# A change to a kernel

A Trainium2 kernel in raw Bass. Each change is traced through the code before it is run; then its result is given, and at the end why.

## The inputs

From the reference program:

~~~python
D_MODEL = 2048
BATCH = 1
SEQ = 256
DEPTH = 1
MIX_WIDTH = D_MODEL
DIFF_WIDTH = MIX_WIDTH // 2
MLA_WIDTH = MIX_WIDTH - DIFF_WIDTH
DIFF_HEAD_DIM = 64
DIFF_V_DIM = 2 * DIFF_HEAD_DIM
DIFF_HEADS = DIFF_WIDTH // DIFF_V_DIM
DIFF_ROT_DIM = DIFF_HEAD_DIM // 4
ROPE_THETA = 500000.0
LAMBDA_INIT_STD = 0.1
MLA_V_DIM = 128
MLA_HEADS = MLA_WIDTH // MLA_V_DIM
MLA_NOPE_DIM = 128
MLA_ROPE_DIM = 64
MLA_ROPE_THETA = 10000.0
Q_LORA_RANK = D_MODEL // 4
KV_LORA_RANK = D_MODEL // 8
D_FF = 4 * D_MODEL
Q_BLOCK = 128
NORM_EPS = 1e-6
N_MOD = 6
DIFF_Q_COLS = DIFF_HEADS * 2 * DIFF_HEAD_DIM
DIFF_K_COLS = DIFF_HEADS * 2 * DIFF_HEAD_DIM
DIFF_V_COLS = DIFF_HEADS * DIFF_V_DIM
IN_COLS = DIFF_Q_COLS + DIFF_K_COLS + DIFF_V_COLS + Q_LORA_RANK + KV_LORA_RANK + MLA_ROPE_DIM
HEAD_DIM = 64
A_Q_HEADS = 12
A_KV_HEADS = 4
A_GROUP = A_Q_HEADS // A_KV_HEADS
WINDOW = 128
BLOCK = 128
B_HEADS = 12
C_HEADS = 4
C_HEAD_DIM = 128
MEM_TOKENS = 256
N_BRANCHES = 3
EPS = 1e-6
def setup_inputs(seed=0):
    out = dict(first_inputs(seed))
    for name, value in second_inputs(seed + 1).items():
        if name != "x":
            out[name + "_2"] = value
    return out
def setup_inputs(seed=0):
    import zlib
    import numpy as np
    out = dict(_drawn_inputs(seed))
    spreads = {}
    factors = {'g_norm_mix': 8.0,
     'lambda_q1': 46.634,
     'lambda_k1': 64.0,
     'lambda_q2': 8.0,
     'lambda_k2': 8.0,
     'g_diff_sub': 7.286,
     'g_q_a': 8.0,
     'g_kv_a': 8.0,
     'g_norm_ffn': 3.498,
     'g_final': 2.795,
     'norm_gain_2': 7.348,
     'mem_norm_gain_2': 8.0,
     'q_gain_a_2': 8.0,
     'k_gain_a_2': 8.0,
     'sinks_a_2': 64.0,
     'q_gain_b_2': 8.0,
     'k_gain_b_2': 8.0,
     'q_gain_c_2': 8.0,
     'k_gain_c_2': 8.0}
    for name, (base, spread) in spreads.items():
        noise = np.random.default_rng([zlib.crc32(name.encode()), seed]).standard_normal(out[name].shape)
        drawn = base * np.exp(spread * noise) if base else spread * noise
        out[name] = __import__('jax').numpy.asarray(drawn.astype(out[name].dtype))
    for name, factor in factors.items():
        out[name] = (out[name] * factor).astype(out[name].dtype)
    return out
~~~

## The kernel

This version passes the check below. Parts that the changes do not touch are left out, as marked.

~~~python
from collections import deque
from contextlib import ExitStack
import numpy as np
import concourse.bass as bass
from concourse import mybir
F32 = mybir.dt.float32
F32R = mybir.dt.float32r
I32 = mybir.dt.int32
ALU = mybir.AluOpType
ACT = mybir.ActivationFunctionType
AX = mybir.AxisListType.X
P = 128
D = 2048
EPS = 1e-6
LAM0 = 0.8 - 0.6 * float(np.exp(-0.0))
NRAW, NSPLIT = 4, 3
MAGIC = 12582912.0
RSEED = float(0x5F3759DF)
TWO_PI = (6.28125, 1.93500518798828125e-3, 3.0199160510240e-7)
PI_CLAMP = 3.1415925
C_ID, C_ONE, C_U, C_REL, C_MASK, C_INV, C_END = 0, 128, 256, 512, 896, 1280, 1320
V_SHM, V_SCM, V_SHF, V_SCF, V_GM, V_GF, V_N2, V_MN = [16 * i for i in range(8)]
V_C, V_QA, V_KVA, V_SUB, V_QGA, V_KGA, V_QGB, V_KGB, V_QGC, V_KGC, V_GG, V_END = (
    128, 144, 148, 150, 151, 152, 153, 154, 155, 156, 157, 173)
class Queue:
    def __init__(self, sem):
        self.sem, self.n, self.items = sem, 0, []
    def put(self, fn, *waits, mark=True):
        flat = []
        for w in waits:
            flat += w if isinstance(w, list) else [w]
        self.items.append((flat, fn, self.sem if mark else None, 1))
        self.n += mark
        return (self.sem, self.n)
    def dma(self, out, in_, counter, *waits):
        flat = []
        for w in waits:
            flat += w if isinstance(w, list) else [w]
        counter[1] += 16
        self.items.append((flat, lambda e: e.dma_start(out, in_), counter[0], 16))
        return (counter[0], counter[1])
    def tok(self):
        return (self.sem, self.n)
    def run(self, eng):
        seen = {}
        for waits, fn, sem, by in self.items:
            for s, v in waits:
                if v > seen.get(id(s), 0):
                    eng.wait_ge(s, v)
                    seen[id(s)] = v
            ins = fn(eng)
            if sem is not None:
                ins.then_inc(sem, by)
class Bank:
    def __init__(self, ap):
        self.ap, self.free, self.busy = ap, [], False
    def release(self, tokens):
        self.free, self.busy = tokens, False
class Lhs:
    def __init__(self, hi, lo, n):
        self.hi, self.lo, self.ready, self.free = hi, lo, [None] * (n // 2), []
# ... lines 62 to 64 left out
def build(nc, ctx, a, out):
    def sb(name, shape, dt=F32, scope=ctx):
        return scope.enter_context(nc.sbuf_tensor(name, shape, dt))
    def sem(name):
        return ctx.enter_context(nc.semaphore(name))
    PE, AC, DV, PO = (Queue(sem(f"s_{n}")) for n in ("pe", "act", "dve", "pool"))
# ... lines 71 to 73 left out
    rows = [Bank(sb(f"row{i}", [P, 2, 512])) for i in range(3)]
# ... lines 75 to 80 left out
    cst = sb("cst", [P, C_END])
    vec = sb("vec", [P, V_END])
# ... lines 83 to 85 left out
    mv = sb("mv", [P, 2, 512])
    hn_sq = Bank(sb("hn_sq", [P, 1024]))
    trig = sb("trig", [P, 2, 80])
    SQ = [hn_sq]
    rot = [sb(f"rot{i}", [P, 128]) for i in range(4)]
    G = [ctx.enter_context(nc.psum_tensor(f"g{i}", [P, 512], F32)) for i in range(4)]
    gfree = [[], []]
    GB = [Bank(g) for g in G]
    S0, S1, T, O = (Bank(ctx.enter_context(nc.psum_tensor(n, [P, 512], F32))) for n in ("pS0", "pS1", "pT", "pO"))
    SB, TB, OB, SOB = [S0, S1], [T], [O], [S0, S1, O]
    ident = cst[:, C_ID:C_ID + 128]
    ones = cst[:, C_ONE:C_ONE + 128]
    tri = cst[:, C_U:C_U + 256]
    used = [0]
    def sm(n):
        used[0] += n
        assert used[0] <= 640
        return small[:, used[0] - n:used[0]]
# ... lines 104 to 107 left out
    def grab(ring):
        while all(b.busy for b in ring):
            yield
        b = nxt(ring)
        while b.busy:
            b = nxt(ring)
        b.busy = True
        return b
    def grab2(ring):
        while sum(not b.busy for b in ring) < 2:
# ... lines 118 to 127 left out
        while all(b.busy for b in ring):
# ... lines 129 to 146 left out
    raw_sem = [[sem(f"s_raw{i}"), 0] for i in range(NRAW)]
# ... lines 148 to 150 left out
    def load_to(i):
        while state["load"] < min(i, len(plan)):
            j = state["load"]
            kind, src, n, _ = plan[j]
            dst = raw[:, j % NRAW, 0:2 * n].rearrange("p (k n) -> p k n", k=2)
            landed[j] = SP.dma(dst, src.rearrange("(k p) n -> p k n", p=P), raw_sem[j % NRAW], raw_free[j % NRAW])
            state["load"] += 1
# ... lines 158 to 161 left out
        src = raw[:, j % NRAW, 0:2 * n]
# ... lines 163 to 177 left out
    def consume_to(i):
        while state["split"] < min(i, len(plan)):
            consume()
# ... lines 181 to 185 left out
    bg = deque()
    started, counts, t_of = set(), {}, {}
    def pump(n=1, width=2):
        for _ in range(n):
            live = 0
            for g in list(bg):
                if live < width or g in started:
                    started.add(g)
                    live += 1
                    if next(g, "end") == "end":
                        bg.remove(g)
# ... lines 197 to 199 left out
    def drain(width=2):
        while bg:
            pump(1, width)
            spare()
    def mark(name, tok):
        counts[name] = counts.get(name, 0) + 1
        t_of[name] = tok
# ... lines 207 to 209 left out
    def run(u, steps=1, width=2):
        par = state["unit"] % 2
        state["unit"] += 1
        lhs, n, K = u["lhs"], u["n"], u["K"]
        for b in GB[2 * par:2 * par + 2]:
            while b.busy:
                pump(1, 4)
            gfree[par] = gfree[par] + b.free
            b.free = []
        for i, j in enumerate(u["tiles"]):
            consume_to(ahead_of(j))
            s, t_lo = halves[j]
            pair = i + u["k_off"] // 2
            while lhs.ready[pair] is None:
                pump(1, 3)
            for kk in range(2):
                k = 2 * i + kk
                ka = k + u["k_off"]
                h = whi[:, s % NSPLIT, kk * n:kk * n + n]
                l = wlo[:, s % NSPLIT, kk * n:kk * n + n]
                for t in range(2):
                    o = G[2 * par + t][:, 0:n]
                    xh = lhs.hi[:, ka, t * P:t * P + P]
                    xl = lhs.lo[:, ka, t * P:t * P + P]
                    first, last = k == 0, k == K - 1
                    w = [t_lo, lhs.ready[pair]] + (gfree[par] if first else [])
                    PE.put(lambda e, o=o, x=xh, w=h, f=first: e.matmul(o, x, w, start=f, stop=False), w, mark=False)
                    PE.put(lambda e, o=o, x=xh, w=l: e.matmul(o, x, w, start=False, stop=False), mark=False)
                    tok = PE.put(lambda e, o=o, x=xl, w=h, f=last: e.matmul(o, x, w, start=False, stop=f),
                                 mark=kk == 1 and t == 1)
            read[s] = [tok]
            pump(steps, width)
        u["tok"], u["par"] = tok, par
        lhs.free = [tok]
        return par, tok
    nwt = [small[:, 0:32], small[:, 32:64], small[:, 64:96]]
    used[0] = 96
    def rsqrt(ss, n, scale, dst, *waits):
        v, y, t = (x[:, 0:n] for x in nwt)
        k = DV.put(lambda e: e.tensor_scalar(v, ss, scale, EPS, ALU.mult, ALU.add), *waits)
        k = DV.put(lambda e: e.tensor_scalar(y.bitcast(I32), v.bitcast(I32), -0.5, RSEED, ALU.mult, ALU.add), k)
        for i in range(3):
            o = dst if i == 2 else y
            k = DV.put(lambda e: e.tensor_tensor(t, v, y, ALU.mult), k)
            k = DV.put(lambda e: e.tensor_tensor(t, t, y, ALU.mult), k)
            k = DV.put(lambda e: e.tensor_scalar(t, t, -0.5, 1.5, ALU.mult, ALU.add), k)
            k = DV.put(lambda e, o=o: e.tensor_tensor(o, y, t, ALU.mult), k)
        return k
    def split_from(bank, n_k, scales, lhs, k0, tok, extra=()):
        for i in range(n_k):
            src = bank.ap[:, 256 * i:256 * i + 256]
# ... lines 261 to 263 left out
        for i in range(n_k):
            src = bank.ap[:, 256 * i:256 * i + 256]
            hi, lo = lhs.hi[:, k0 + i, :], lhs.lo[:, k0 + i, :]
            tl = DV.put(lambda e, o=lo, s=src, c=scales[i], h=hi: e.scalar_tensor_tensor(
                out=o, in0=s, scalar=c, in1=h.bitcast(F32), op0=ALU.mult, op1=ALU.subtract), th, lhs.free, *extra)
        bank.release([tl])
        lhs.ready[k0 // 2] = tl
    def turn_rows(bank, blocks, *waits):
        for i, src in enumerate(blocks):
            o = bank.ap[:, i * P:i * P + P]
            tok = PE.put(lambda e, o=o, s=src: e.transpose(o, s, ident), *waits, bank.free, mark=i == len(blocks) - 1)
        return tok
# ... lines 276 to 286 stand in the diff
    lhs_q, lhs_kv, lhs_f, lhs_yz, lhs_y = (Lhs(None, None, n) for n in (4, 2, 16, 16, 16))
    def mix(us, adas, first=0):
        built = []
        total = sum((k[1] if isinstance(k, tuple) else k) // 2 for *_, k, _ in us)
# ... lines 291 to 305 left out
    w_mkv, w_in, w_out = a["w_mem_kv_2"][0], a["w_in"][0], a["w_out"][0]
    u_mem = mix([(w_mkv, 0, 512, 16, lhs_mem), (w_mkv, 512, 512, 16, lhs_mem)], parts([0, 4, 1, 5]))
# ... lines 308 to 344 left out
    def gate_plan(j, b):
        u_g[j, b], = mix([(w2, 6156 + D * b + 512 * j, 512, 16, A_)], [])
    for b in range(3):
        gate_plan(0, b)
    for j in range(4):
        for b in range(3):
            if j:
                gate_plan(j, b)
# ... lines 353 to 359 stand in the diff
    ada_done = {}
    silu = sm(16)
    ready_c = {}
    def ada_part(src, t_in, c, k0):
        if k0 == 0:
            accs.append(nxt(acc))
# ... lines 366 to 381 stand in the diff
    def ada_token(c):
        while c not in ada_done:
            ada_reduce(*sums_due.popleft()[1])
        return ada_done[c]
    gate_bias = {}
    def ada_reduce(c, b):
# ... lines 388 to 404 stand in the diff
            t = DV.put(lambda e: e.tensor_tensor(dst, T.ap[:, 0:4], bias, ALU.add), tok, ready_c["vec"])
            if sec % 2:
                gcol = vec[:, (V_GM if sec == 1 else V_GF) + 4 * (c % 4):][:, 0:4]
                tf = DV.put(lambda e: e.scalar_tensor_tensor(out=dst, in0=dst, scalar=1.0, in1=gcol, op0=ALU.add,
                                                             op1=ALU.mult), t)
                ada_done[c] = tf
            else:
# ... lines 412 to 418 stand in the diff
        c = [sem(f"s_ld{len(misc)}"), 0]
# ... lines 420 to 444 stand in the diff
    k1 = DV.put(lambda e: e.scalar_tensor_tensor(out=ec, in0=ec, scalar=1.0, in1=cc, op0=ALU.add, op1=ALU.mult), k1)
    ready_c["silu"] = DV.put(lambda e: e.tensor_scalar(silu, ec, 0.5, None, ALU.mult), k1)
    k = DV.put(lambda e: e.tensor_scalar(vec[:, V_SUB:V_SUB + 1], vec[:, V_SUB:V_SUB + 1], 1.0 - LAM0, None,
                                         ALU.mult), k)
    k = DV.put(lambda e: e.tensor_scalar(vec[:, V_QGA:V_QGA + 1], vec[:, V_QGA:V_QGA + 1], 0.125, None, ALU.mult), k)
    k = DV.put(lambda e: e.tensor_scalar(vec[:, V_QGB:V_QGB + 1], vec[:, V_QGB:V_QGB + 1], 0.125, None, ALU.mult), k)
    k = DV.put(lambda e: e.tensor_tensor(vec[:, V_GG:V_GG + 16], vec[:, V_GG:V_GG + 16], vec[:, V_N2:V_N2 + 16],
# ... lines 452 to 530 stand in the diff
        n = 2 * segs
        ss, rr = st.ap[:, 0:n], st.ap[:, 16:16 + n]
        v = r.ap[:, :, off:off + segs * width].rearrange("p t (s w) -> p t s w", w=width)
        sq = sq_.ap[:, 0:n * width].rearrange("p (n w) -> p n w", w=width)
        for t in range(2):
            k = PO.put(lambda e, t=t: e.tensor_tensor(sq[:, segs * t:segs * t + segs], v[:, t], v[:, t], ALU.mult),
# ... lines 537 to 548 left out
    def mem_keys(r, tok):
        yield from heads_norm(r, 4, 128, tok)
        for j in range(2):
            b = yield from grab(SB)
            k = turn_rows(b, [r.ap[:, t, (2 * j + i) * P:(2 * j + i + 1) * P] for i in range(2) for t in range(2)], r.norm)
            yield
            k2 = AC.put(lambda e, b=b, j=j: e.activation(mkT[:, 2 * j:2 * j + 2, :].rearrange("p a b -> p (a b)"),
                                                    b.ap[:, :], ACT.Copy, scale=vec[:, V_KGC:V_KGC + 1]), k, t_vec)
            b.release([k2])
# ... lines 558 to 578 stand in the diff
            kk = 2 * j + i
            gcol, scol = mods[:, 16 * (sec + 1) + kk:][:, 0:1], mods[:, 16 * sec + kk:][:, 0:1]
            tt = DV.put(lambda e, i=i, g=gcol, s=scol: e.tensor_scalar(
                tm.ap[:, 256 * i:256 * i + 256], b.ap[:, 256 * i:256 * i + 256], g, s, ALU.mult, ALU.add),
# ... lines 583 to 586 left out
        th = AC.put(lambda e: e.activation(hi, tm.ap[:, :], ACT.Copy), tt, lhsA.free)
        yield
        tl = DV.put(lambda e: e.tensor_tensor(lo, tm.ap[:, :], hi.bitcast(F32), ALU.subtract), th, lhsA.free)
        tm.release([tl])
# ... lines 591 to 597 stand in the diff
    region2 = sb("region2", [P, 8192], F32, att)
    part = [region[:, 1024 * i:1024 * i + 1024].rearrange("p (t d) -> p t d", t=2) for i in range(6)]
    omla = region[:, 2048:4096].rearrange("p (t d) -> p t d", t=2)
    odiff = [region[:, 4096 + 1024 * j:5120 + 1024 * j].rearrange("p (t d) -> p t d", t=2) for j in range(2)]
    vm = region[:, 6144:8192].rearrange("p (t d) -> p t d", t=2)
    qnT = region[:, 8192:10240].rearrange("p (h q) -> p h q", h=8)
# ... lines 604 to 608 left out
    krT = hn_sq.ap[:, 0:256]
    lhs_q.hi, lhs_q.lo = lhsA.hi[:, 0:4, :], lhsA.lo[:, 0:4, :]
    lhs_kv.hi, lhs_kv.lo = lhsA.hi[:, 4:6, :], lhsA.lo[:, 4:6, :]
    def rope(x1, x2, segs, half, c0, tok):
        for t in range(2):
            cos = trig[:, t, c0:c0 + half].rearrange("p (a w) -> p a w", a=1).to_broadcast([P, segs, half])
# ... lines 615 to 621 stand in the diff
            k = PO.put(lambda e, r=r, v=v: e.tensor_tensor(v, r[2], r[3], ALU.add), ks)
        return k
    def normed(r, ks, n, d0, extra=()):
        ssq, rq = sm(2), sm(2)
        j = yield from grab(tmps)
        for t in range(2):
            k = AC.put(lambda e, t=t: e.activation(j.ap[:, 0:n], r.ap[:, t, 0:n], ACT.Square,
                                                   accum_out=ssq[:, t:t + 1]), ks, j.free, [AC.tok()])
# ... lines 630 to 640 left out
    def g_kvlat(r, ks):
        kr = rope(r.ap[:, :, 256:288].rearrange("p t (s w) -> p t s w", s=1),
                  r.ap[:, :, 288:320].rearrange("p t (s w) -> p t s w", s=1), 1, 32, 16, ks)
        kr = PO.put(lambda e: e.tensor_copy(r.ap[:, :, 320:384], r.ap[:, :, 256:320]), kr)
# ... lines 645 to 647 left out
        tok = turn_rows(b, [r.ap[:, t, 256:384] for t in range(2)], kr)
# ... lines 649 to 652 left out
    def latents_turned():
        for p in range(3):
            b = take(SB)
            lhs, c0, k0 = (lhs_q, V_QA + 2 * p, 2 * p) if p < 2 else (lhs_kv, V_KVA, 0)
# ... lines 657 to 659 left out
    def g_qk(r, ks, dst, h0, scale, name):
# ... lines 661 to 664 left out
        for p in range(2):
# ... lines 666 to 669 left out
            kk = AC.put(lambda e, o=o, b=b: e.activation(o, b.ap[:, :], ACT.Copy, scale=scale), tok, fence)
# ... lines 671 to 677 left out
    def diff_head(h):
# ... lines 679 to 691 left out
        for c, b in enumerate(bs):
            mc = m.ap[:, 2 * c:2 * c + 2]
            km = DV.put(lambda e, mc=mc, b=b: e.reduce_max(mc, b.ap[:, :].rearrange("p (a b) -> p a b", a=2), AX),
                        tok, m.free)
            km = DV.put(lambda e, mc=mc: e.tensor_scalar(mc, mc, -1.0, None, ALU.mult), km)
            for t in range(2):
                i = 2 * c + t
                ke = AC.put(lambda e, i=i, b=b, t=t: e.activation(
                    pb.ap[:, i, :], b.ap[:, 256 * t:256 * t + 256], ACT.Exp, bias=m.ap[:, i:i + 1],
                    accum_out=s.ap[:, i:i + 1]), km, pb.free, s.free)
            b.release([ke])
# ... lines 703 to 709 stand in the diff
            kt = DV.put(lambda e, t=t: e.scalar_tensor_tensor(out=pb.ap[:, t, :], in0=pb.ap[:, t, :],
                                                              scalar=s.ap[:, t:t + 1], in1=pb.ap[:, 2 + t, :],
                                                              op0=ALU.mult, op1=ALU.add), kt)
        s.release([kt])
        T = yield from grab(TB)
        tok = turn_rows(T, [pb.ap[:, t, P * i:P * i + P] for i in range(2) for t in range(2)], kt)
# ... lines 716 to 728 left out
        dst = odiff[j][:, :, P * hh:P * hh + P]
        k = DV.put(lambda e: e.tensor_copy(dst, O.ap[:, 0:256].rearrange("p (t d) -> p t d", t=2)), tok, fence)
        for t in range(2):
            ka = AC.put(lambda e, t=t: e.activation(O.ap[:, 256 + P * t:384 + P * t], O.ap[:, P * t:P * t + P], ACT.Square,
                                                    accum_out=ssd[:, 8 * j + 4 * t + hh:][:, 0:1]), tok, k)
# ... lines 734 to 763 left out
    def softmax_pv(b, tok, scale, vals, v0, dh, v_name, dst, d0, fold=None):
# ... lines 765 to 767 left out
        km = DV.put(lambda e: e.reduce_max(m.ap[:, 0:2], b.ap[:, :].rearrange("p (a b) -> p a b", a=2), AX),
                    tok, m.free)
        km = DV.put(lambda e: e.tensor_scalar(m.ap[:, 0:2], m.ap[:, 0:2], -scale, None, ALU.mult), km)
        for t in range(2):
            ke = AC.put(lambda e, t=t: e.activation(
                pb.ap[:, t, :], b.ap[:, 256 * t:256 * t + 256], ACT.Exp, bias=m.ap[:, t:t + 1], scale=scale,
                accum_out=s.ap[:, t:t + 1]), km, pb.free, s.free)
# ... lines 775 to 777 left out
        kr = DV.put(lambda e: e.reciprocal(s.ap[:, 0:2], s.ap[:, 0:2]), ke)
        if fold:
            kr = DV.put(lambda e: e.tensor_tensor(s.ap[:, 0:2], s.ap[:, 0:2], fold, ALU.mult), kr)
        T = yield from grab(TB)
        tok = turn_rows(T, [pb.ap[:, t, P * i:P * i + P] for i in range(2) for t in range(2)], ke)
# ... lines 783 to 806 left out
        t_of[id(dst), d0] = k
# ... lines 808 to 810 left out
        T = yield from grab(TB)
        w = [t_of[id(omla), P * h] for h in (2 * p, 2 * p + 1)]
        tok = turn_rows(T, [omla[:, t, (2 * p + i) * P:(2 * p + i + 1) * P] for i in range(2) for t in range(2)],
                        w)
# ... lines 815 to 817 left out
        par, tok = run(u, **kw)
        r = take(rows)
        return r, evac2(par, tok, u["n"], r.ap[:, :, 0:u["n"]], r.free)
    def sum_parts(u, i, dst, *waits):
        par, tok = u
        gfree[par] = [DV.put(lambda e, t=t: e.tensor_tensor(dst[:, t, :], G[2 * par + t][:, :],
                                                            part[i][:, t, :], ALU.add),
                             tok, t_of["part", i], *waits) for t in range(2)]
# ... lines 826 to 829 left out
        T = yield from grab(TB)
        tok = turn_rows(T, [r.ap[:, t, 192 * j:192 * j + P] for j in range(2) for t in range(2)], ks)
# ... lines 832 to 838 left out
        tok = turn_rows(T2, [r.ap[:, t, 384:512] for t in range(2)], kc)
# ... lines 840 to 848 left out
        T = yield from grab(TB)
        tok = turn_rows(T, [r.ap[:, t, 256 * j:256 * j + P] for j in range(2) for t in range(2)], ks)
# ... lines 851 to 867 left out
        r, ks = row_unit(u_q[2 * i], width=4)
        bg.appendleft(g_q(r, ks, i))
        r, ks = row_unit(u_q[2 * i + 1], steps=2, width=4)
# ... lines 871 to 874 left out
        par, tok = run(u_h0[i], width=3)
# ... lines 876 to 878 left out
    r, ks = row_unit(u_lat[0], width=3)
    bg.append(g_lat(r, ks))
    r, ks = row_unit(u_lat[1], width=3)
# ... lines 882 to 912 left out
    drain(width=4)
# ... lines 914 to 919 left out
    hn_sq.free = fence
# ... lines 921 to 924 left out
    def add_in(u, j, g, stats, g_tok, **kw):
        par, tok = run(u, **kw)
        toks, fr = [], []
        for t in range(2):
# ... lines 929 to 936 left out
            if stats:
                q = hn_sq.ap[:, 512 * t:512 * t + 512]
                ka = AC.put(lambda e, t=t, xc=xc, q=q: e.activation(q, xc, ACT.Square,
                                                                    accum_out=ssr[:, 4 * t + j:4 * t + j + 1]),
# ... lines 941 to 944 left out
    def norm_rows(dst, *waits):
        k = DV.put(lambda e: e.reduce_sum(dst, ssr.rearrange("p (t j) -> p t j", j=4), AX), *waits)
# ... lines 947 to 949 left out
    drain()
    k = norm_rows(rr1, [t_of["ssr", j] for j in range(4)])
    lhsA.ready = [None] * 8
    def chunk(jc):
        r = yield from grab(rows)
        xc = [xr[:, t, 512 * jc:512 * jc + 512] for t in range(2)]
        kr = [AC.put(lambda e: e.activation(r.ap[:, 0, :], xc[0], ACT.Copy, scale=rr1[:, 0:1]), k_rr, r.free, x_tok[jc]),
              DV.put(lambda e: e.tensor_scalar(r.ap[:, 1, :], xc[1], rr1[:, 1:2], None, ALU.mult), k_rr, r.free,
# ... lines 958 to 964 stand in the diff
        ada_token(c)
    for jc in range(4):
        bg.append(chunk(jc))
    gate_bias[5] = load(PO, gt[:, :], a["b_ada"][0:1, 5 * D:6 * D].to_broadcast([P, D]), [DV.tok()])
    ssg = sm(8)
    def final_chunk(j):
        for p in range(2):
            k0 = 4 * j + 2 * p
# ... lines 973 to 976 left out
        for t in range(2):
# ... lines 978 to 981 left out
            t_of["ssg"] = AC.put(lambda e, t=t, xc=xc, q=q: e.activation(q, xc, ACT.Square,
                                                                         accum_out=ssg[:, 4 * t + j:4 * t + j + 1]),
                                 k, [AC.tok()])
        hn_sq.free = [t_of["ssg"]]
    def relu2(r, ks, i):
        for p in range(2):
# ... lines 988 to 993 left out
            k0 = 4 * i + 2 * p
# ... lines 995 to 1021 left out
    drain()
# ... lines 1023 to 1029 left out
    xcnt = [sem("s_xf"), 0]
# ... lines 1031 to 1051 left out
    def z_unit(name, z0):
        u = u_2[name]
        n = u["n"]
        par, tok = run(u)
        fr = []
        for t in range(2):
            tm = idle(tmps)
            k = AC.put(lambda e, t=t, tm=tm: e.activation(tm.ap[:, 0:n], G[2 * par + t][:, 0:n], ACT.Tanh,
                                                          scale=r2h[:, t:t + 1]), tok, tm.free, t_r2)
# ... lines 1061 to 1069 left out
        par, tok = run(u)
        r = take(rows)
        return r, evac2(par, tok, u["n"], r.ap[:, :, 0:u["n"]], r.free, t_r2, scale=r2s)
    def turn_to(blocks, dsts, cols, names, *waits):
        for i in range(0, len(dsts), 2):
            nb = min(2, len(dsts) - i)
            T = yield from grab(TB)
            tok = turn_rows(T, [b for bl in blocks[i:i + nb] for b in bl], *waits)
# ... lines 1078 to 1109 left out
    def g_c(r, ks, h0, off, also=()):
        yield from heads_norm(r, 2, 128, ks, off)
        yield from turn_to([[r.ap[:, t, off + P * i:off + P * i + P] for t in range(2)] for i in range(2)],
                           [qcT[:, h0 + i, :] for i in range(2)], [vec[:, V_QGC:V_QGC + 1]] * 2, ["qcT"] * 2, r.norm)
        r.release([t_of["turned"], *also])
    fl, fe, ncol = sm(24), sm(24), sm(24)
    cq = sm(24)
# ... lines 1117 to 1123 stand in the diff
        kk = AC.put(lambda e: e.activation(fe, fe, ACT.Ln, bias=1.0), kk)
        return k, kk
    def g_f(k, kk):
        k = DV.put(lambda e: e.tensor_scalar(fl, fl, 0.0, None, ALU.min), k)
        k = DV.put(lambda e: e.tensor_tensor(fl, fl, fe, ALU.subtract), k, kk)
        t_of["nl"] = DV.put(lambda e: e.tensor_scalar(ncol, fl, -1.0, None, ALU.mult), k)
        T = yield from grab(TB)
        PE.put(lambda e: e.matmul(T.ap[:, 0:12], tri[:, 0:128], fl[:, 0:12], start=True, stop=True), k, T.free, mark=False)
        PE.put(lambda e: e.matmul(T.ap[:, 12:24], ones, fl[:, 0:12], start=True, stop=False), mark=False)
        tok = PE.put(lambda e: e.matmul(T.ap[:, 12:24], tri[:, 0:128], fl[:, 12:24], start=False, stop=True))
# ... lines 1134 to 1136 left out
    def causal_head(h, qt, kt, kv, vals, v_tok, z0, kind):
# ... lines 1138 to 1166 left out
        else:
            for n, (c0, w) in enumerate(maps):
                k = DV.put(lambda e, n=n, c0=c0, w=w: e.scalar_tensor_tensor(
                    out=sc[:, c0:c0 + w], in0=b.ap[:, c0:c0 + w], scalar=cq[:, 12 * n + h:12 * n + h + 1],
                    in1=cst[:, C_MASK + c0:C_MASK + c0 + w], op0=ALU.add, op1=ALU.add), tok, pb.free, t_of["cq"])
        b.release([k])
        for n, (c0, w) in enumerate(maps):
# ... lines 1174 to 1180 stand in the diff
        yield
        for n, (c0, w) in enumerate(maps):
            ke = AC.put(lambda e, n=n, c0=c0, w=w: e.activation(sc[:, c0:c0 + w], sc[:, c0:c0 + w], ACT.Exp,
                                                                bias=m.ap[:, n:n + 1], accum_out=s.ap[:, n:n + 1]),
                        km, s.free)
        ks = ke
# ... lines 1187 to 1192 left out
        kr = DV.put(lambda e: e.reciprocal(s.ap[:, 0:2], s.ap[:, 0:2]), ks)
        kr = DV.put(lambda e: e.tensor_tensor(s.ap[:, 0:2], s.ap[:, 0:2], r2h, ALU.mult), kr, t_r2)
        T = yield from grab(TB)
        tok = turn_rows(T, [sc[:, i * P:i * P + P] for i in range(3)], ke)
# ... lines 1197 to 1227 left out
        T = yield from grab(TB)
        tok = turn_rows(T, [z[:, t, (k0 + i) * P:(k0 + i + 1) * P] for i in range(2) for t in range(2)], w)
# ... lines 1230 to 1236 left out
        r, ks = unit2(f"a{i}")
        bg.append(g_a(r, ks, i))
    par, tok = run(u_2["va"])
    t_va = evac2(par, tok, 256, va, t_r2, fence, scale=r2s)
    drain(width=1)
# ... lines 1242 to 1245 left out
    r, ks = unit2("fc")
    drain()
# ... lines 1248 to 1252 left out
    r, ks = unit2("c1")
    bg.append(g_c(r, ks, 2, 0))
    for i in range(2):
        for n, dst, col, nm in (("q", qbT, V_QGB, "qbT"), ("k", kbT, V_KGB, "kbT")):
            r, ks = unit2(f"{n}b{i}")
            bg.append(g_b(r, ks, dst, 3 * i, col, nm))
        par, tok = run(u_2[f"vb{i}"])
        t_vb = evac2(par, tok, 384, vb[:, :, 384 * i:384 * i + 384], t_r2, fence, scale=r2s)
    drain()
# ... lines 1262 to 1265 left out
        par, tok = run(u)
        ks = [AC.put(lambda e, t=t: e.activation(b.ap[:, t, :], G[2 * par + t][:, :], ACT.Tanh, scale=r2h[:, t:t + 1]),
                     tok, b.free, t_r2) for t in range(2)]
        gfree[par] = ks
        b.tok = ks
# ... lines 1271 to 1275 left out
    drain()
    for p in range(3, 8):
        bg.append(turn_z(2 * p))
    drain()
# ... lines 1280 to 1285 left out
    xcnts = [[sem(f"s_xo{i}"), 0] for i in range(2)]
# ... lines 1287 to 1296 left out
        b.tok = PO.dma(b.ap[:, :, :], xf_dram.rearrange("(t p) d -> p t d", p=P)[:, :, 512 * j:512 * j + 512],
                       xcnts[j % 2], b.free, fence)
    load_xo(0)
    load_xo(1)
    for j in range(4):
        y = take(ys)
        for b in range(3):
# ... lines 1304 to 1309 left out
            k0 = (0, 6, 12)[b]
# ... lines 1311 to 1330 left out
    drain()
    ocnt = [sem("s_out"), 0]
    for j in range(4):
        par, tok = run(u_o2[j])
# ... lines 1335 to 1338 left out
        b.free = [SP.dma(out[0].rearrange("(t p) d -> p t d", p=P)[:, :, 512 * j:512 * j + 512], b.ap[:, :, :], ocnt,
                         [k])]
# ... lines 1341 to 1353 left out
    def _(eng):
        DV.run(eng)
    @block.gpsimd
    def _(eng):
        PO.run(eng)
# ... lines 1359 to 1369 stand in the diff
    c[:, C_ID:C_ID + 128] = np.eye(P)
    c[:, C_ONE:C_ONE + 128] = 1
    c[:, C_U:C_U + 256] = q <= k
    rel = q + 128 - k
    far = np.where((rel >= 0) & (rel < 128), rel, 1e30)
    mask = np.where(rel >= 0, 0.0, -1e30)
    c[:, C_REL:C_REL + 384] = np.concatenate([far[:, 128:], far], 1)
    c[:, C_MASK:C_MASK + 384] = np.concatenate([mask[:, 128:], mask], 1)
# ... lines 1378 to 1383 stand in the diff
    nc = bacc.Bacc("TRN2", target_bir_lowering=False, num_devices=1)
# ... lines 1385 to 1390 stand in the diff
    out = nc.dram_tensor("out_0", (1, 2 * P, D), F32, kind="ExternalOutput").ap()
    program(nc, args, out)
    r = run_bass_kernel_spmd(nc, [arrays], core_ids=[0])
    return r.results[0]["out_0"]
~~~

## The check

Each version is built for the chip and then run in the instruction-level simulator with its race detector on. The run must end, and the outputs must be finite and agree with the reference within bounds. A version can fail by a data race, a semaphore race, a deadlock, NaN or inf, wrong values, a read of memory that it has not written, or a refusal by the build. The simulator fills memory that was never written with NaN and refuses most reads of bytes that still belong to an earlier tile.

## Change 1, to the kernel above

~~~diff
--- before.py
+++ after.py
@@ -276,11 +276,8 @@
     def evac2(par, tok, n, dst, *waits, scale=None):
         s0 = 1.0 if scale is None else scale[0]
         t0 = AC.put(lambda e: e.activation(dst[:, 0, :], G[2 * par][:, 0:n], ACT.Copy, scale=s0), tok, *waits)
-        if scale is None:
-            t1 = DV.put(lambda e: e.tensor_copy(dst[:, 1, :], G[2 * par + 1][:, 0:n]), tok, *waits)
-        else:
-            t1 = DV.put(lambda e: e.tensor_scalar(dst[:, 1, :], G[2 * par + 1][:, 0:n], scale[1], None, ALU.mult),
-                        tok, *waits)
+        s1 = 1.0 if scale is None else scale[1]
+        t1 = AC.put(lambda e: e.activation(dst[:, 1, :], G[2 * par + 1][:, 0:n], ACT.Copy, scale=s1), tok, *waits)
         gfree[par] = [t0, t1]
         return [t0, t1]
     lhs_mem = Lhs(None, None, 16)
@@ -353,7 +350,7 @@
             u_br[j, b], = mix([(w_br[b], 512 * j, 512, br_k[b], Lhs(None, None, br_k[b]))], [])
     u_o2 = mix([(a["w_out_2"][0], 512 * i, 512, 16, lhs_y) for i in range(4)], [])
     early = ExitStack()
-    acc = [Bank(sb(f"acc{i}", [P, 2, 512], F32, early)) for i in range(2)]
+    acc = [Bank(sb(f"acc{i}", [P, 512], F32, early)) for i in range(2)]
     region = sb("region", [P, 11264], F32, early)
     start = ExitStack()
     accs, sums_due = deque(), deque()
@@ -366,16 +363,14 @@
         b = accs[-1]
         for kk in range(2):
             k = k0 + kk
-            w, o = src[:, 512 * kk:512 * kk + 512], b.ap[:, kk, :]
+            w, o = src[:, 512 * kk:512 * kk + 512], b.ap[:, :]
             s = silu[:, k:k + 1]
-            if k0 == 0:
-                b.tok = b.tok if kk else [None, None]
-                t = DV.put(lambda e, o=o, w=w, s=s: e.tensor_scalar(o, w, s, None, ALU.mult),
-                           t_in, ready_c["silu"], b.free)
+            if k == 0:
+                t = DV.put(lambda e, w=w, s=s: e.tensor_scalar(o, w, s, None, ALU.mult), t_in, ready_c["silu"], b.free)
             else:
-                t = DV.put(lambda e, o=o, w=w, s=s: e.scalar_tensor_tensor(
-                    out=o, in0=w, scalar=s, in1=o, op0=ALU.mult, op1=ALU.add), t_in, b.tok[kk])
-            b.tok[kk] = t
+                t = DV.put(lambda e, w=w, s=s: e.scalar_tensor_tensor(
+                    out=o, in0=w, scalar=s, in1=o, op0=ALU.mult, op1=ALU.add), t_in, b.tok)
+            b.tok = t
         if k0 == 14:
             sums_due.append((state["split"] + 4, (c, b)))
         return t
@@ -388,17 +383,13 @@
         T = take(TB)
         if c // 4 in (2, 5):
             j = c % 4
-            for i in range(2):
-                tok = PE.put(lambda e, i=i: e.matmul(T.ap[:, :], ones, b.ap[:, i, :], start=i == 0, stop=i == 1),
-                             b.tok, T.free, t_cst)
+            tok = PE.put(lambda e: e.matmul(T.ap[:, :], ones, b.ap[:, :], start=True, stop=True), b.tok, T.free, t_cst)
             dst = gt[:, 512 * j:512 * j + 512]
             ada_done[c] = DV.put(lambda e: e.tensor_tensor(dst, T.ap[:, :], dst, ALU.add), tok, gate_bias[c // 4])
         else:
             for m in range(4):
-                for i in range(2):
-                    tok = PE.put(lambda e, i=i, m=m: e.matmul(T.ap[:, m:m + 1], b.ap[:, i, P * m:P * m + P],
-                                                              ones[:, 0:1], start=i == 0, stop=i == 1),
-                                 b.tok, T.free, t_cst)
+                tok = PE.put(lambda e, m=m: e.matmul(T.ap[:, m:m + 1], b.ap[:, P * m:P * m + P], ones[:, 0:1],
+                                                     start=True, stop=True), b.tok, T.free, t_cst)
             sec = {0: 0, 1: 1, 3: 2, 4: 3}[c // 4]
             c4 = 16 * sec + 4 * (c % 4)
             dst, bias = mods[:, c4:c4 + 4], vec[:, c4:c4 + 4]
@@ -412,7 +403,6 @@
                 ada_done[c] = t
         T.release([ada_done[c]])
         b.free = [tok]
-    vrow = region[:, 10240:10496]
     gt = region[:, 0:2048]
     misc = []
     def load(q, dst, src, *waits):
@@ -420,25 +410,12 @@
         misc.append(c)
         return q.dma(dst, src, c, *waits)
     t_cst = load(AC, cst[:, :], a["const_tile"])
-    v1, v2 = [sem("s_v1"), 0], [sem("s_v2"), 0]
-    srcs = [a["b_ada"][0:1, D * q:D * q + D] for q in (0, 1, 3, 4)]
-    srcs += [a[n] for n in ("g_norm_mix", "g_norm_ffn", "norm_gain_2", "mem_norm_gain_2")]
-    for i, src in enumerate(srcs):
-        t_v1 = AC.dma(vrow[16 * i:16 * i + 16, 0:128], src.rearrange("a (r c) -> (a r) c", c=P), v1)
-    for name, r0 in (("c", V_C), ("g_q_a", V_QA), ("g_kv_a", V_KVA), ("g_diff_sub", V_SUB), ("q_gain_c_2", V_QGC),
-                     ("k_gain_c_2", V_KGC)):
-        n = a[name].shape[1] // P
-        t_v2 = AC.dma(vrow[r0 - 128:r0 - 128 + n, 128:256], a[name].rearrange("a (r c) -> (a r) c", c=P), v2)
-    t_v2 = AC.dma(vrow[V_GG - 128:V_GG - 112, 128:256], a["g_final"].rearrange("(r c) -> r c", c=P), v2)
-    for name, r0 in (("q_gain_a_2", V_QGA), ("k_gain_a_2", V_KGA), ("q_gain_b_2", V_QGB), ("k_gain_b_2", V_KGB)):
-        for half in range(2):
-            t_v2 = AC.dma(vrow[r0 - 128:r0 - 127, 128 + 64 * half:192 + 64 * half], a[name], v2)
-    k = PE.put(lambda e: e.transpose(T.ap[:, 0:128], vrow[:, 0:128], ident), t_v1, t_cst)
-    nv = V_END - 128
-    k = PE.put(lambda e: e.transpose(T.ap[:, 128:V_END], vrow[0:nv, 128:256], cst[0:nv, C_ID:C_ID + nv]), t_v2)
-    k = DV.put(lambda e: e.tensor_copy(vec[:, :], T.ap[:, 0:V_END]), k)
-    T.free = [k]
-    ready_c["vec"] = k
+    t_cols = load(AC, vec[:, :], a["columns"])
+    xs = region[:, 6144:10240].rearrange("p (t d) -> p t d", t=2)
+    ms = region[:, 0:4096].rearrange("p (t d) -> p t d", t=2)
+    mem_rows = a["mem_2"][0].rearrange("(t p) d -> p t d", p=P)
+    t_m = [load(AC, ms[:, :, D // 2 * q:D // 2 * (q + 1)], mem_rows[:, :, D // 2 * q:D // 2 * (q + 1)]) for q in range(2)]
+    k = ready_c["vec"] = t_cols
     cc = vec[:, V_C:V_C + 16]
     ec = sm(16)
     k1 = AC.put(lambda e: e.activation(ec, cc, ACT.Tanh, scale=0.5), k)
@@ -452,79 +429,80 @@
                                          ALU.mult), k)
     t_vec = DV.put(lambda e: e.tensor_scalar(vec[:, V_QGC:V_QGC + 1], vec[:, V_QGC:V_QGC + 1], 128.0 ** -0.5, None,
                                              ALU.mult), k)
-    xs = region[:, 6144:10240].rearrange("p (t d) -> p t d", t=2)
-    ms = region[:, 0:4096].rearrange("p (t d) -> p t d", t=2)
     lhs_mem.hi = sb("lhsM_hi", [P, 16, 256], F32R, start)
     lhs_mem.lo = sb("lhsM_lo", [P, 16, 256], F32R, start)
-    t_x = load(AC, xs[:, :, :], a["x"][0].rearrange("(t p) d -> p t d", p=P))
-    t_m = load(AC, ms[:, :, :], a["mem_2"][0].rearrange("(t p) d -> p t d", p=P))
+    load_to(2)
     posi = small[:, used[0]:used[0] + 2].bitcast(I32)
     used[0] += 2
-    pcnt = [sem("s_pos"), 0]
-    for t in range(2):
-        t_pos = AC.dma(posi[:, t:t + 1], a["positions"][0, t * P:t * P + P].rearrange("(p a) -> p a", a=1), pcnt)
-    lamv = region[:, 10496:10752].rearrange("p (a b) -> p a b", a=4)
-    lcnt = [sem("s_lam"), 0]
-    for i, n in enumerate(("lambda_q1", "lambda_k1", "lambda_q2", "lambda_k2")):
-        t_lam = AC.dma(lamv[:, i, :], a[n].to_broadcast([P, 64]), lcnt)
-    sink = sm(12)
-    t_sink = load(AC, sink, a["sinks_a_2"].to_broadcast([P, 12]))
-    bfor = sm(12)
-    t_bfor = load(AC, bfor, a["b_forget_2"].to_broadcast([P, 12]))
+    t_pos = load(AC, posi, a["position_columns"])
+    rowv = region[:, 10496:10776]
+    t_rows = load(AC, rowv, a["short_rows"].to_broadcast([P, 280]))
+    lamv = rowv[:, 0:256].rearrange("p (a b) -> p a b", a=4)
+    sink, bfor = sm(12), sm(12)
+    t_x = load(AC, xs[:, :, :], a["x"][0].rearrange("(t p) d -> p t d", p=P))
     posf, ang = sm(2), sm(80)
-    red = [region[:, 10752:10832], region[:, 10832:10912]]
-    inv = cst[:, C_INV:C_INV + 40]
-    k = DV.put(lambda e: e.tensor_copy(posf, posi), t_pos)
-    for t in range(2):
-        k = DV.put(lambda e, t=t: e.tensor_scalar(ang[:, 40 * t:40 * t + 40], inv, posf[:, t:t + 1], None, ALU.mult),
-                   k, t_cst)
-    k = DV.put(lambda e: e.tensor_scalar(red[0][:, :], ang, float(1 / (2 * np.pi)), MAGIC, ALU.mult, ALU.add), k)
-    k = DV.put(lambda e: e.tensor_scalar(red[0][:, :], red[0][:, :], MAGIC, None, ALU.subtract), k)
-    for c in TWO_PI:
-        k = DV.put(lambda e, c=c: e.scalar_tensor_tensor(out=ang, in0=red[0][:, :], scalar=-c, in1=ang, op0=ALU.mult,
-                                                         op1=ALU.add), k)
-    k = DV.put(lambda e: e.tensor_scalar(ang, ang, PI_CLAMP, -PI_CLAMP, ALU.min, ALU.max), k)
-    k = DV.put(lambda e: e.tensor_scalar(red[1][:, :], ang, -1.0, None, ALU.mult), k)
-    k = DV.put(lambda e: e.tensor_tensor(red[1][:, :], red[1][:, :], ang, ALU.max), k)
-    k = DV.put(lambda e: e.tensor_scalar(red[1][:, :], red[1][:, :], -1.0, float(np.pi / 2), ALU.mult, ALU.add), k)
-    for src, off in ((red[1][:, :], 0), (ang, 1)):
-        for t in range(2):
-            t_trig = AC.put(lambda e, s=src, t=t, o=off: e.activation(trig[:, t, 8 * o:8 * o + 8],
-                                                                    s[:, 40 * t:40 * t + 8], ACT.Sin), k)
-            t_trig = AC.put(lambda e, s=src, t=t, o=off: e.activation(trig[:, t, 16 + 32 * o:48 + 32 * o],
-                                                                    s[:, 40 * t + 8:40 * t + 40], ACT.Sin), k)
+    red = [region[:, 10784:10864], region[:, 10864:10944]]
     lsum, nlam = sm(2), sm(1)
-    for i in range(2):
-        k = DV.put(lambda e, i=i: e.tensor_tensor(lamv[:, 2 * i, :], lamv[:, 2 * i, :], lamv[:, 2 * i + 1, :], ALU.mult),
-                   t_lam)
-        k = DV.put(lambda e, i=i: e.reduce_sum(lsum[:, i:i + 1], lamv[:, 2 * i, :], AX), k)
-    k = AC.put(lambda e: e.activation(lsum, lsum, ACT.Exp), k)
-    k = DV.put(lambda e: e.tensor_tensor(nlam, lsum[:, 1:2], lsum[:, 0:1], ALU.subtract), k)
-    t_nlam = DV.put(lambda e: e.tensor_scalar(nlam, nlam, -LAM0, None, ALU.add), k)
+    def angles():
+        inv = cst[:, C_INV:C_INV + 40]
+        k = DV.put(lambda e: e.tensor_copy(posf, posi), t_pos)
+        for t in range(2):
+            k = DV.put(lambda e, t=t: e.tensor_scalar(ang[:, 40 * t:40 * t + 40], inv, posf[:, t:t + 1], None, ALU.mult),
+                       k, t_cst)
+        k = DV.put(lambda e: e.tensor_scalar(red[0][:, :], ang, float(1 / (2 * np.pi)), MAGIC, ALU.mult, ALU.add), k)
+        k = DV.put(lambda e: e.tensor_scalar(red[0][:, :], red[0][:, :], MAGIC, None, ALU.subtract), k)
+        for c in TWO_PI:
+            k = DV.put(lambda e, c=c: e.scalar_tensor_tensor(out=ang, in0=red[0][:, :], scalar=-c, in1=ang, op0=ALU.mult,
+                                                             op1=ALU.add), k)
+        k = DV.put(lambda e: e.tensor_scalar(ang, ang, PI_CLAMP, -PI_CLAMP, ALU.min, ALU.max), k)
+        k = DV.put(lambda e: e.tensor_scalar(red[1][:, :], ang, -1.0, None, ALU.mult), k)
+        k = DV.put(lambda e: e.tensor_tensor(red[1][:, :], red[1][:, :], ang, ALU.max), k)
+        k = DV.put(lambda e: e.tensor_scalar(red[1][:, :], red[1][:, :], -1.0, float(np.pi / 2), ALU.mult, ALU.add), k)
+        for src, off in ((red[1][:, :], 0), (ang, 1)):
+            for t in range(2):
+                t_trig = AC.put(lambda e, s=src, t=t, o=off: e.activation(trig[:, t, 8 * o:8 * o + 8],
+                                                                        s[:, 40 * t:40 * t + 8], ACT.Sin), k)
+                t_trig = AC.put(lambda e, s=src, t=t, o=off: e.activation(trig[:, t, 16 + 32 * o:48 + 32 * o],
+                                                                        s[:, 40 * t + 8:40 * t + 40], ACT.Sin), k)
+        t_of["trig"] = t_trig
+    def lam():
+        for i in range(2):
+            k = DV.put(lambda e, i=i: e.tensor_tensor(lamv[:, 2 * i, :], lamv[:, 2 * i, :], lamv[:, 2 * i + 1, :], ALU.mult),
+                       t_rows)
+            k = DV.put(lambda e, i=i: e.reduce_sum(lsum[:, i:i + 1], lamv[:, 2 * i, :], AX), k)
+        k = AC.put(lambda e: e.activation(lsum, lsum, ACT.Exp), k)
+        k = DV.put(lambda e: e.tensor_tensor(nlam, lsum[:, 1:2], lsum[:, 0:1], ALU.subtract), k)
+        t_nlam = DV.put(lambda e: e.tensor_scalar(nlam, nlam, -LAM0, None, ALU.add), k)
+        t_of["nlam"] = t_nlam
+        DV.put(lambda e: e.tensor_copy(sink, rowv[:, 256:268]), t_rows)
+        t_of["rows"] = DV.put(lambda e: e.tensor_copy(bfor, rowv[:, 268:280]), t_rows)
     ssx, ssm, rx, rm = sm(4), sm(4), sm(2), sm(2)
-    consume_to(4)
-    for src, ss, tl in ((ms, ssm, t_m), (xs, ssx, t_x)):
+    def row_norms(src, tl, ss, r_, name):
+        yield from grab(SQ)
         for t in range(2):
             for q in range(2):
-                kx = AC.put(lambda e, t=t, q=q, src=src, ss=ss: e.activation(
-                    hn_sq.ap[:, :], src[:, t, 1024 * q:1024 * q + 1024], ACT.Square,
-                    accum_out=ss[:, 2 * t + q:2 * t + q + 1]), tl, [AC.tok()])
-    hn_sq.free = [kx]
+                kx = AC.put(lambda e, t=t, q=q: e.activation(hn_sq.ap[:, :], src[:, t, 1024 * q:1024 * q + 1024],
+                                                             ACT.Square, accum_out=ss[:, 2 * t + q:2 * t + q + 1]),
+                            tl, hn_sq.free, [AC.tok()])
+                yield
+        hn_sq.release([kx])
+        k = DV.put(lambda e: e.reduce_sum(r_, ss.rearrange("p (t q) -> p t q", q=2), AX), kx)
+        t_of[name] = rsqrt(r_, 2, 1.0 / D, r_, k)
+        if name == "rx":
+            for t in range(2):
+                t_of["xs"] = PO.put(lambda e, t=t: e.tensor_scalar(xs[:, t, :], xs[:, t, :], rx[:, t:t + 1], None,
+                                                                   ALU.mult), t_of["rx"])
+                yield
     def mem_turned(j):
         b = yield from grab(SOB)
-        tok = turn_rows(b, [ms[:, t, (2 * j + i) * P:(2 * j + i + 1) * P] for i in range(2) for t in range(2)], t_m, t_cst)
+        tok = turn_rows(b, [ms[:, t, (2 * j + i) * P:(2 * j + i + 1) * P] for i in range(2) for t in range(2)], t_m[j // 4],
+                        t_cst)
         yield
         split_from(b, 2, [vec[:, V_MN + 2 * j + i:V_MN + 2 * j + i + 1] for i in range(2)], lhs_mem, 2 * j, tok,
                    [t_vec])
     for j in range(8):
         bg.append(mem_turned(j))
-    pump(3, 3)
-    for ss, r_ in ((ssm, rm), (ssx, rx)):
-        k = DV.put(lambda e, ss=ss, r_=r_: e.reduce_sum(r_, ss.rearrange("p (t q) -> p t q", q=2), AX), kx)
-        k = rsqrt(r_, 2, 1.0 / D, r_, k)
-    t_rm = k
-    for t in range(2):
-        t_xs = PO.put(lambda e, t=t: e.tensor_scalar(xs[:, t, :], xs[:, t, :], rx[:, t:t + 1], None, ALU.mult), k)
+    bg.append(row_norms(ms, t_m, ssm, rm, "rm"))
     def heads_norm(r, segs, width, tok, off=0):
         st = yield from grab(hns)
         sq_ = yield from grab(SQ)
@@ -558,21 +536,27 @@
             ready_c["mkT"] = k2
             yield
         r.release([k])
-    par, tok = run(u_mem[0])
+    par, tok = run(u_mem[0], width=3)
+    drain()
     r = take(rows)
-    ks = evac2(par, tok, 512, r.ap, t_rm, r.free, scale=(rm[:, 0:1], rm[:, 1:2]))
+    ks = evac2(par, tok, 512, r.ap, t_of["rm"], r.free, scale=(rm[:, 0:1], rm[:, 1:2]))
     bg.append(mem_keys(r, ks))
+    bg.append(row_norms(xs, t_x, ssx, rx, "rx"))
+    angles()
+    lam()
     par, tok = run(u_mem[1])
-    t_of["mv"] = evac2(par, tok, 512, mv, t_rm, scale=(rm[:, 0:1], rm[:, 1:2]))
+    t_of["mv"] = evac2(par, tok, 512, mv, t_of["rm"], scale=(rm[:, 0:1], rm[:, 1:2]))
     consume_to(state["split"] + 1)
     for c in (0, 4, 1, 5):
         ada_token(c)
+    while "xs" not in t_of:
+        pump()
     def modulated(j, src, src_tok, sec, ready=None):
         cs = [4 * sec + (sec // 2) * 4 + j // 2, 4 * sec + (sec // 2) * 4 + 4 + j // 2]
         while any(c not in ada_done for c in cs):
             yield
         b = yield from grab(SOB)
-        tok = turn_rows(b, src, src_tok)
+        tok = turn_rows(b, src, src_tok())
         yield
         tm = yield from grab(tmps)
         for i in range(2):
@@ -591,7 +575,7 @@
         lhsA.ready[j] = tl
     for j in range(8):
         bg.append(modulated(j, [xs[:, t, (2 * j + i) * P:(2 * j + i + 1) * P] for i in range(2) for t in range(2)],
-                            [t_xs], 0))
+                            lambda: t_of["xs"], 0))
     fence = [PE.tok(), AC.tok(), DV.tok(), PO.tok()]
     start.close()
     att = ExitStack()
@@ -615,7 +599,7 @@
             sin = trig[:, t, c0 + half:c0 + 2 * half].rearrange("p (a w) -> p a w", a=1).to_broadcast([P, segs, half])
             r = [x[:, 0:segs * half].rearrange("p (s w) -> p s w", w=half) for x in rot]
             u, v = x1[:, t], x2[:, t]
-            w = [tok, t_trig, [PO.tok()]]
+            w = [tok, t_of["trig"], [PO.tok()]]
             ks = [PO.put(lambda e, o=o, i0=i0, i1=i1: e.tensor_tensor(o, i0, i1, ALU.mult), *w)
                   for o, i0, i1 in ((r[0], u, cos), (r[1], v, sin), (r[2], v, cos), (r[3], u, sin))]
             PO.put(lambda e, r=r, u=u: e.tensor_tensor(u, r[0], r[1], ALU.subtract), ks)
@@ -703,7 +687,7 @@
         m.release([ke])
         yield
         k = DV.put(lambda e: e.reciprocal(s.ap, s.ap), ke)
-        k = DV.put(lambda e: e.tensor_scalar(s.ap[:, 2:4], s.ap[:, 2:4], nlam, None, ALU.mult), k, t_nlam)
+        k = DV.put(lambda e: e.tensor_scalar(s.ap[:, 2:4], s.ap[:, 2:4], nlam, None, ALU.mult), k, t_of["nlam"])
         for t in range(2):
             kt = DV.put(lambda e, t=t: e.tensor_scalar(pb.ap[:, 2 + t, :], pb.ap[:, 2 + t, :], s.ap[:, 2 + t:3 + t], None,
                                                        ALU.mult), k)
@@ -958,7 +942,7 @@
                      x_tok[jc])]
         for p in range(2):
             yield from modulated(2 * jc + p, [r.ap[:, t, 256 * p + P * i:256 * p + P * i + P] for i in range(2)
-                                              for t in range(2)], kr, 2)
+                                              for t in range(2)], lambda: kr, 2)
         r.release([PE.tok()])
     k_rr = k
     for c in range(12, 20):
@@ -1117,7 +1101,7 @@
     def forget(r, ks):
         for t in range(2):
             k = DV.put(lambda e, t=t: e.tensor_tensor(fl[:, 12 * t:12 * t + 12], r.ap[:, t, 0:12], bfor, ALU.add),
-                       ks, t_bfor)
+                       ks, t_of["rows"])
         kk = DV.put(lambda e: e.tensor_scalar(fe, fl, -1.0, None, ALU.mult), k)
         kk = DV.put(lambda e: e.tensor_tensor(fe, fe, fl, ALU.max), kk)
         kk = AC.put(lambda e: e.activation(fe, fe, ACT.Exp, scale=-1.0), kk)
@@ -1174,7 +1158,7 @@
             km = DV.put(lambda e, n=n, c0=c0, w=w: e.reduce_max(m.ap[:, n:n + 1], sc[:, c0:c0 + w], AX), k, m.free)
         if kind == "a":
             km = DV.put(lambda e: e.tensor_scalar(m.ap[:, 0:2], m.ap[:, 0:2], sink[:, h:h + 1], -1.0, ALU.max, ALU.mult),
-                        km, t_sink)
+                        km, t_of["rows"])
             km = DV.put(lambda e: e.tensor_scalar(m.ap[:, 2:4], m.ap[:, 0:2], sink[:, h:h + 1], None, ALU.add), km)
         else:
             km = DV.put(lambda e: e.tensor_scalar(m.ap[:, 0:2], m.ap[:, 0:2], -1.0, None, ALU.mult), km)
@@ -1359,11 +1343,8 @@
     @block.tensor
     def _(eng):
         PE.run(eng)
-NAMES = ["x", "c", "positions", "w_ada", "b_ada", "g_norm_mix", "w_in", "lambda_q1", "lambda_k1", "lambda_q2",
-         "lambda_k2", "g_diff_sub", "g_q_a", "w_q_b", "g_kv_a", "w_kv_b", "w_out", "g_norm_ffn", "w_ff1", "w_ff2",
-         "g_final", "mem_2", "norm_gain_2", "mem_norm_gain_2", "w_in_2", "b_forget_2", "q_gain_a_2", "k_gain_a_2",
-         "sinks_a_2", "q_gain_b_2", "k_gain_b_2", "q_gain_c_2", "k_gain_c_2", "w_mem_kv_2", "w_branch_a_2",
-         "w_branch_b_2", "w_branch_c_2", "w_out_2"]
+NAMES = ["x", "w_ada", "b_ada", "w_in", "w_q_b", "w_kv_b", "w_out", "w_ff1", "w_ff2", "g_final", "mem_2", "w_in_2",
+         "w_mem_kv_2", "w_branch_a_2", "w_branch_b_2", "w_branch_c_2", "w_out_2"]
 def const_tile():
     c = np.zeros((P, C_END), np.float32)
     q, k = np.arange(P)[:, None], np.arange(256)[None, :]
@@ -1378,6 +1359,18 @@
     c[:, C_INV:C_INV + 8] = 1 / 500000.0 ** (np.arange(0, 16, 2) / 16)
     c[:, C_INV + 8:C_INV + 40] = 1 / 10000.0 ** (np.arange(0, 64, 2) / 64)
     return c
+def vectors(v):
+    b = np.reshape(v["b_ada"], (6, 16, P))
+    rows = [b[0], b[1], b[3], b[4]]
+    rows += [np.reshape(v[n], (-1, P)) for n in ("g_norm_mix", "g_norm_ffn", "norm_gain_2", "mem_norm_gain_2", "c",
+                                                 "g_q_a", "g_kv_a", "g_diff_sub")]
+    rows += [np.tile(np.reshape(v[n], (1, 64)), (1, 2)) for n in ("q_gain_a_2", "k_gain_a_2", "q_gain_b_2",
+                                                                  "k_gain_b_2")]
+    rows += [np.reshape(v[n], (-1, P)) for n in ("q_gain_c_2", "k_gain_c_2", "g_final")]
+    short = [np.reshape(v[n], (1, -1)) for n in ("lambda_q1", "lambda_k1", "lambda_q2", "lambda_k2", "sinks_a_2",
+                                                 "b_forget_2")]
+    return {"columns": np.ascontiguousarray(np.concatenate(rows, 0).T), "short_rows": np.concatenate(short, 1),
+            "position_columns": np.ascontiguousarray(np.reshape(v["positions"], (2, P)).T)}
 def kernel(**inputs):
     import concourse.bacc as bacc
     from concourse.bass_utils import run_bass_kernel_spmd
@@ -1385,6 +1378,7 @@
     arrays, args = {}, {}
     given = {n: np.ascontiguousarray(inputs[n]) for n in NAMES}
     given["const_tile"] = const_tile()
+    given.update(vectors(inputs))
     for name, v in given.items():
         arrays[f"in_{name}"] = v
         args[name] = nc.dram_tensor(f"in_{name}", v.shape, mybir.dt.from_np(v.dtype), kind="ExternalInput").ap()
~~~

### Trace

1. The diff in order.
- `evac2`: the second half moves from DV to AC, same G bank and destination.
- `acc`: from [P, 2, 512] to [P, 512]. `ada_part` keeps one running sum and `ada_reduce` does one matmul per output.
- `vrow` and its PE transposes into T go. `vec` arrives by one DMA of `columns`, `posi` by one, and lambdas, sinks and forget bias through `rowv` = region 10496:10776.
- `ms` loads in two column halves. `load_to(2)` is added and `consume_to(4)` goes.
- Angles and lambda become functions called after `u_mem[0]`.
- Row norms become a generator on `SQ`. `t_xs`, `t_rm`, `t_trig`, `t_nlam`, `t_sink`, `t_bfor` become `t_of` entries.
- `modulated` takes a callable. `NAMES` shrinks and `vectors` is added.

2. `evac2`. Does the AC write keep every wait? It waits on `tok, *waits` as the DV one did, and `gfree[par] = [t0, t1]` still holds both tokens. ScalarE may read PSUM, and a [P, 1] scale is legal there (the Trainium skill's ScalarE page allows per-partition pointers). Both reads are on one engine, in different banks. Closed.

3. `ada_part`. k = 0: `tensor_scalar` writes acc and waits on `b.free`. k = 1, same call: `scalar_tensor_tensor` waits on `b.tok`, set at the end of the k = 0 trip. k = 2 in the next call waits on k = 1; k = 15 ends the chain. The lambdas leave `o` unbound, but each call has its own frame and `o` is the same view on both trips. Does k > 0 still see silu? The k = 0 op waited on `ready_c["silu"]` and the chain carries it. Closed.

4. `ada_reduce`. The sum over 128 partitions of one accumulator equals the old two-part sum. Four matmuls with `start=True` write columns 0 to 3 of T. Each start clears the bank's written-bits, yet the PSUM page says data stays, and none of these accumulates. Token 4 is waited on by DV before the read. `b.free = [tok]` covers the last acc read, since matmuls complete in order. Closed.

5. Layout of `columns`. b_ada sections give 4 x 16 = 64 rows, four gains reach 128, c reaches 144 (V_QA), g_q_a 148, g_kv_a 150, g_diff_sub 151, four tiled gains 155 (V_QGC), two more 157 (V_GG), g_final 173 = V_END. The b_ada order 0, 1, 3, 4 matches the old `srcs`. The transpose is [128, 173], matching `vec`. Tiling by two reproduces the old half-row DMAs. Correct.

6. `short_rows`: 4 x 64 = 256, sinks 256:268, forget 268:280. `lam` copies exactly those. `red` sits at 10784:10864 and 10864:10944, clear of 10776 and below 11264. `position_columns` puts positions[t*128+p] at [p, t], as before. Correct.

7. First readers of `vec`. The tanh on AC waits on `k = t_cols`; the V_SUB scaling on DV waits on the same `k`; the DV silu step waits on the tanh, which carries it. `split_from` is given `t_vec`. Readers of `cst`: the removed PE transposes had carried `t_cst`, but `mem_turned` passes `t_cst` to PE first, and `angles` gives it to DV. Closed.

8. `ms` halves. Trip j = 0 reads columns 0:256, j = 3 ends at 1024, both wait on `t_m[0]`; j = 4 to 7 read 1024:2048 and wait on `t_m[1]`. `row_norms` waits on the whole list, which `put` flattens. Each half has its own semaphore, so no shared count.

9. Removed `consume_to(4)`. Can `run` stall? It calls `consume_to(ahead_of(j))` before reading `halves[j]`; `ahead_of` is left out but is called unchanged. While `lhs.ready[pair]` is None it pumps width 3: the `mem_turned` generators are first in `bg`, take S0, S1 or O, and release in `split_from`. `row_norms` is ninth and holds only `hn_sq`. The explicit `drain()` then finishes it, so `t_of["rm"]` exists at the `evac2` call.

10. `hn_sq` shared by `mem_keys` and the x norms. `mem_keys` is appended first and takes hns, then SQ; the x norm waits in `grab(SQ)`. If the order were reversed, the norm holds SQ only and needs nothing else. No cycle. Its Squares wait on `hn_sq.free` and `AC.tok()`, covering the Pool writes of `heads_norm` through the release tokens (release line left out). The loop `while "xs" not in t_of: pump()` ends, as the norm stays in `bg` until it sets the key.

11. Temps `nwt` in `rsqrt`. Could interleaved generators overlap on v, y, t? `rsqrt` has no yield, so its DV sequence is contiguous. In `row_norms` its first op waits on the preceding `reduce_sum` token, a later DV count than any earlier `rsqrt` op. Ordered.

12. `xs` scaling. PO waits on `rx`; rx follows the Squares, which waited on `t_x`. `t_of["xs"]` ends as the t = 1 token; `s_pool` counts both. It is set before `modulated` runs, and the lambda returns a tuple that `turn_rows` passes as a wait. For `chunk`, `lambda: kr` returns the list in its own frame; `put` flattens it.

13. Fence. Are all uses of region 0:4096 and 10496:10944 queued before it? `ms` users ended in `drain()`; `angles()` and `lam()` ran before `u_mem[1]`; the x norm ended at the loop. The four tokens are taken after all of them, before `start.close()` frees lhsM. `sink` and `bfor` now live in `small`, so later reuse of region is harmless; their readers wait on `t_of["rows"]`, the second copy, whose DV count includes the first.

14. Names. `t_of["trig"]` and `t_of["nlam"]` are set before `rope` and `diff_head` run. `g_final`, `b_ada`, `x`, `mem_2` remain in `NAMES`; no printed line reads a dropped one through `a`. SBUF shrinks by 4 KiB per partition, and `sm` totals are unchanged.

15. Weighing. No printed line breaks an order, a layout or a lifetime. The riskiest new access is the x norm's scratch in `hn_sq` beside `mem_keys`, closed by `grab(SQ)` with `hn_sq.free`, and by the loop on `"xs"` before the fence. Left-out lines (`heads_norm`'s release, `ahead_of`, `spare`) leave some doubt. The forecast is a pass.

Verdict before the run: it passes the check (chance of passing: 83 in 100).

### Result

The version passed the check.

## Why change 1 passed

A near version failed with a data race:

~~~text
RaceCondition: Single-core race (core 0)
WRITE(hn_sq) without proper synchronization with prior op WRITE(hn_sq) which is Pool instruction #6, but this WRITE is only synchronized with Pool instructions through #4.
Prior Instruction I-9879 :  PL TensorTensor wait:S[s_act]>=32 out=[dt.float32@hn_sq_set:[[1024, 128], [1, 512]]] in=[dt.float32@row0_set:[[1024, 128], [1, 512]], dt.float32@row0_set:[[1024, 128], [1, 512]]] op=AluOpType.mult  update:S[s_pool]++1
[cut]
~~~

From that version to this one:

~~~diff
--- before.py
+++ after.py
@@ -479,11 +479,12 @@
     ssx, ssm, rx, rm = sm(4), sm(4), sm(2), sm(2)
     def row_norms(src, tl, ss, r_, name):
+        yield from grab(SQ)
         for t in range(2):
             for q in range(2):
                 kx = AC.put(lambda e, t=t, q=q: e.activation(hn_sq.ap[:, :], src[:, t, 1024 * q:1024 * q + 1024],
                                                              ACT.Square, accum_out=ss[:, 2 * t + q:2 * t + q + 1]),
-                            tl, [AC.tok()])
+                            tl, hn_sq.free, [AC.tok()])
                 yield
-        hn_sq.free = [kx]
+        hn_sq.release([kx])
         k = DV.put(lambda e: e.reduce_sum(r_, ss.rearrange("p (t q) -> p t q", q=2), AX), kx)
         t_of[name] = rsqrt(r_, 2, 1.0 / D, r_, k)
~~~

`hn_sq` has two users close together. `mem_keys` goes through `heads_norm`, which takes `hn_sq` with `grab(SQ)` and has Pool write squares of `row0` into it. The x pass of `row_norms`, appended right after it, has ACT write its Squares to `hn_sq.ap[:, :]`.

Three lines keep them apart. `yield from grab(SQ)` holds the norm back while the bank is busy. The wait on `hn_sq.free` carries the previous holder's tokens. `hn_sq.release([kx])` hands the bank on with the norm's own token.

The near version had none of these. Its Squares waited only on `tl` and `[AC.tok()]`, an ACT token that says nothing about Pool, and `hn_sq.free = [kx]` replaced the holder's tokens without any claim. The message matches: the prior write is Pool instruction #6, a `TensorTensor` mult from `row0` to `hn_sq`, while the later write is ordered only through #4. That later write's instruction line is cut. The diff between the two versions changes only `row_norms`, and `drain()` ends the memory pass before `mem_keys` is appended, so the write is an x-norm Square.

The rule comes from the message: two writes to the same bytes by different engines need a wait that covers the earlier one. The architecture page likewise says that engines synchronize only through semaphores. `heads_norm`'s release line is left out, so its exact tokens are not shown.

On a chip. No chip run of this version is shown, and a pass in the simulator leaves that open.

The trace in hindsight. The forecast was right. Step 10 decided it, naming `grab(SQ)` and `hn_sq.free` between `mem_keys` and the x norm, the place where the near version raced. It rested on `heads_norm`'s left-out release; the pass supports that reading.

Step 13 rests on too weak a ground in "the x norm ended at the loop". `t_of["xs"]` is set at t = 0 and a `yield` follows, so `while "xs" not in t_of: pump()` guarantees only the first Pool scaling. Were the second still unqueued, it would come at the norm's next turn. Here the eight pumps of `run(u_mem[1])` carry the norm to its end before the loop, so the `modulated` generators get the t = 1 token. Step 15 repeats the claim with "by the loop on "xs" before the fence".

Step 9 leaned on the left-out `ahead_of`; the pass settles that nothing stalled in the simulator.

To carry over. When straight-line code that uses a shared scratch buffer becomes a generator interleaved with another user of it, check that it claims the buffer, waits on the last holder's tokens, which must cover every engine that used it, and releases it with its own.
